# A change to a kernel

A Trainium2 kernel in raw Bass. Each change is traced through the code before it is run; then its result is given, and at the end why.

## The inputs

From the reference program:

~~~python
D_MODEL = 2048
BATCH = 1
SEQ = 256
DEPTH = 1
CHUNK = 64
PLE_DIM = 256
DN_HEADS = 16
DN_HEAD_DIM = 128
DN_WIDTH = DN_HEADS * DN_HEAD_DIM
SHORT_CONV = 4
CONV_CH = D_MODEL
CONV_KERNEL = 31
N_BRANCHES = 2
EPS = 1e-6
IN_SIZES = (3 * DN_WIDTH,
            DN_WIDTH,
            DN_HEADS,
            DN_HEADS,
            2 * CONV_CH,
            CONV_CH,
            N_BRANCHES * D_MODEL)
IN_COLS = sum(IN_SIZES)
N_HEADS = 16
QK_NOPE_DIM = 128
ROPE_DIM = 64
V_HEAD_DIM = 128
Q_LORA_RANK = 512
KV_LORA_RANK = 512
MLA_WIDTH = N_HEADS * V_HEAD_DIM
CONV_WIDTH = D_MODEL
CONV_K = 3
ROPE_THETA = 10000.0
RMS_EPS = 1e-6
BLOCK_Q = 128
IN_SPLIT = [
    Q_LORA_RANK,
    KV_LORA_RANK,
    ROPE_DIM,
    MLA_WIDTH,
    CONV_WIDTH,
    CONV_WIDTH,
    CONV_WIDTH,
    CONV_WIDTH,
    D_MODEL,
    D_MODEL,
]
IN_TOTAL = sum(IN_SPLIT)
_drawn_inputs = setup_inputs
def setup_inputs(seed=0):
    out = dict(first_inputs(seed))
    for name, value in second_inputs(seed + 1).items():
        if name != "x":
            out[name + "_2"] = value
    return out
def setup_inputs(seed=0):
    import zlib
    import numpy as np
    out = dict(_drawn_inputs(seed))
    spreads = {}
    factors = {'b_gate': 8.0,
     'b_dw': 2.892,
     'ln_b': 6.536,
     'pre_norm_g_2': 2.822,
     'q_a_norm_g_2': 8.0,
     'kv_a_norm_g_2': 8.0,
     'post_norm_g_2': 5.432}
    for name, (base, spread) in spreads.items():
        noise = np.random.default_rng([zlib.crc32(name.encode()), seed]).standard_normal(out[name].shape)
        drawn = base * np.exp(spread * noise) if base else spread * noise
        out[name] = __import__('jax').numpy.asarray(drawn.astype(out[name].dtype))
    for name, factor in factors.items():
        out[name] = (out[name] * factor).astype(out[name].dtype)
    return out
~~~

## The kernel

This version passes the check below. Parts that the changes do not touch are left out, as marked.

~~~python
from contextlib import ExitStack
import concourse.bass as bass
from concourse import mybir
ALU = mybir.AluOpType
ACT = mybir.ActivationFunctionType
AX = mybir.AxisListType
F32 = mybir.dt.float32
F32R = mybir.dt.float32r
I32 = mybir.dt.int32
P = 128
TOK = 256
TT = TOK // P
D = 2048
KT = D // P
NB = 512
NJ = D // NB
CT = NB // P
# ... lines 18 to 27 left out
HEADS, DK = 16, 128
SEQ_CHUNK = 64
GH = 4
TURNS = [h for m in range(GH // 2) for h in (m, m + GH // 2)]
TAPS = 31
LEVELS = 5
NCH = TOK // SEQ_CHUNK
SCAN = 2 * (NCH - 1)
CHUNK_ROWS = [slice(c * SEQ_CHUNK, (c + 1) * SEQ_CHUNK) for c in range(TOK // 2 // SEQ_CHUNK)]
SHORT = 4
# ... lines 38 to 65 left out
R_DW, R_BDW, R_LNG, R_LNB, R_GPRE, R_GPRE2, R_CW2, R_SC = 0, 31, 32, 33, 34, 35, 36, 40
N_ROWS = R_SC + 3 * SHORT
# ... lines 68 to 84 left out
ROW_SLOT = P // KT
SLOT_GAINS, SLOT_SC = R_LNG // ROW_SLOT, R_SC // ROW_SLOT
N_GAINS = R_CW2 + 3 - R_LNG
SLOTS = SLOT_SC + 2
AT_ROWS2 = N_ROWS % ROW_SLOT * KT
# ... lines 90 to 95 stand in the diff
LN_SILU, LN_GATE, LN_HI, LN_LO = (9, 15, 19, 23), (10, 16, 19, 24), (11, 17, 20, 25), (14, 18, 22, 26)
PARTS = 64 / D
class Phase:
    def __init__(self, k0, h0, b0, iters, halves, blocks):
        self.k0, self.h0, self.b0, self.iters = k0, h0, b0, iters
# ... lines 101 to 142 left out
class Chain:
    def __init__(self, eng, sem):
        self.eng, self.sem, self.n = eng, sem, 0
    def inc(self, ins):
        ins.then_inc(self.sem, 1)
        self.n += 1
    def wait(self, lag=0):
        if self.n > lag:
            self.eng.wait_ge(self.sem, self.n - lag)
    def link(self, ins):
        self.inc(ins)
        self.wait()
    def step(self):
        self.eng.sem_inc(self.sem, 1)
        self.n += 1
        self.wait()
# ... lines 159 to 163 left out
def build_layer(nc, t, out):
# ... lines 165 to 167 left out
    def sem(name):
        if name not in sems:
            sems[name] = ctx.enter_context(nc.semaphore(name))
        return sems[name]
# ... lines 172 to 189 left out
    with ctx:
# ... lines 191 to 195 left out
        lvl = sb("lvl", [P, LEVELS, SEQ_CHUNK])
        m1u = sb("m1u", [P, SEQ_CHUNK])
        tri_c, ident_c = sb("tri_c", [P, SEQ_CHUNK]), sb("ident_c", [P, SEQ_CHUNK])
        ones_mean = sb("ones_mean", [P, P])
        pc = sb("pc", [P, KT, N_ROWS])
# ... lines 201 to 256 left out
        with ExitStack() as st:
            s1 = lambda n, shape, dt=F32: sb(n, shape, dt, st)
            praw = s1("praw", [P, TT, NB])
            cpad = s1("cpad", [P, GH, SHORT - 1 + TOK])
            cy = s1("cy", [P, GH, TOK])
            cth = s1("cth", [P, TT, NB])
            qtok, qd = s1("qtok", [P, TT, GH, DK]), s1("qd", [P, TT, GH, DK])
            ktok, kb = s1("ktok", [P, TT, GH, DK]), s1("kb", [P, TT, GH, DK])
            kbe, ke = s1("kbe", [P, TT, GH, DK]), s1("ke", [P, TT, GH, DK])
            vb = s1("vb", [P, TT, GH, DK])
            sz = s1("sz", [P, TT, GH, DK])
            wq4 = s1("wq4", [P, 3, GH, SHORT])
# ... lines 269 to 274 left out
            decT, xs, bf, uinv, tinv = [s1(n, [P, TT, GH, SEQ_CHUNK]) for n in ("decT", "xs", "bf", "uinv", "tinv")]
            qkT = s1("qkT", [P, TT, GH, SEQ_CHUNK])
            state = s1("state", [P, GH, DK])
            oh, ol = s1("oh", [P, GH, TOK], F32R), s1("ol", [P, GH, TOK], F32R)
            gm, us, wT, otok, osq = xs, qd, kbT, qT, kT
        with ExitStack() as st:
            gy = sb("gy", [P, TT, D], F32, st)
# ... lines 282 to 330 left out
        acc_free = [sem("acc0_free"), sem("acc1_free")]
        def used(ph, hl, i=0):
# ... lines 333 to 424 left out
        def _(pool):
# ... lines 426 to 430 left out
            pool.sem_inc(sem("mask_ready"), 1)
            c.link(g.memset(neg_half[:], -0.5))
            def rsqrt(dst, src, scale, ready, value, post=None, half=None, square=None):
                pool.wait_ge(ready, value)
# ... lines 435 to 442 left out
                pool.sem_inc(sem("rstd_ready"), 1)
# ... lines 444 to 464 left out
            pool.sem_inc(sem("mask_ready"), 1)
# ... lines 466 to 483 left out
            c.wait()
            pool.sem_inc(sem("mask_ready"), 1)
            def bias(i):
                pool.dma_start(bgt[:, 0, :], t["b_gate"][0, bass.ds(i * NB, NB)].partition_broadcast(P)).then_inc(sem("bias_landed"), 16)
                pool.dma_start(bgt[:, 1, :], t["b_gate"][0, bass.ds(i * NB + D, NB)].partition_broadcast(P)).then_inc(sem("bias_landed"), 16)
# ... lines 489 to 520 left out
            def columns_k(i, first):
# ... lines 522 to 527 left out
                pool.sem_inc(sem("cols_ready"), 1)
            def delta_norm(d):
# ... lines 530 to 533 left out
                pool.sem_inc(sem("o_rstd"), 1)
            def delta_out(d):
                pool.wait_ge(sem("oT_lo"), 2 * (d + 1))
# ... lines 537 to 610 left out
            pool.sem_inc(sem("mask_ready"), 1)
            rsqrt(stat[:, 48:50], stat[:, 44:46], 1.0 / LORA, acc_free[0], freed(PH["QA"], 0))
            rsqrt(stat[:, 50:52], stat[:, 46:48], 1.0 / LORA, acc_free[1], freed(PH["KVA"], 0))
            pool.sem_inc(sem("ost_free"), 1)
            pool.sem_inc(sem("ct_free"), 1)
            c.restart()
            for i in range(NJ):
                pool.wait_ge(sem("ost_ready"), i + 1)
                c.step()
                pool.dma_start(o_dram[bass.ds(i, 1)].rearrange("a p n -> p (a n)"), ost[:].rearrange("p t h d -> p (t h d)")).then_inc(sem("o_out"), 16)
                pool.wait_ge(sem("o_out"), i * 16 + 16)
                pool.sem_inc(sem("ost_free"), 1)
                pool.wait_ge(sem("c_lo"), i + 1)
                c.step()
                for n, r in enumerate((r1h, r1l)):
                    pool.dma_start(cT_dram[n, bass.ds(i, 1)].rearrange("a p n -> p (a n)"),
                                   r[:, 2 * CT:3 * CT].rearrange("p a b -> p (a b)")).then_inc(sem("cT_out"), 16)
                pool.wait_ge(sem("cT_out"), i * 32 + 32)
                pool.sem_inc(sem("ct_free"), 1)
# ... lines 630 to 643 left out
        def _(act):
# ... lines 645 to 655 left out
            def sig(ins, name, value):
                ins.then_inc(sem(name), 1)
                act.wait_ge(sem(name), value)
# ... lines 659 to 667 left out
            def x_hi(m):
                stationary_hi(r1h, 2 * m, m % 4, [pc[:, 2 * m + q, R_GPRE:R_GPRE + 1] for q in range(2)],
# ... lines 670 to 679 left out
            def decays_softplus():
# ... lines 681 to 685 left out
                act.sem_inc(sem("table_ready"), 1)
            def decays_exp():
# ... lines 688 to 691 left out
                act.sem_inc(sem("table_ready"), 1)
            def decays_kend():
                act.wait_ge(sem("prep_ready"), PREP_KEND)
                c.link(A(kend[:], kend[:], ACT.Exp))
                act.sem_inc(sem("table_ready"), 1)
            def rope_sines():
# ... lines 698 to 700 left out
                act.sem_inc(sem("table_ready"), 1)
# ... lines 702 to 709 left out
            def upad_copy(i):
# ... lines 711 to 713 left out
                const = lambda a, r: pc[:, bass.ds(i * CT + a, 1), r:r + 1].rearrange("p a n -> p (a n)")
# ... lines 715 to 719 left out
            def gate_tanh(kind, tile, ph, bl, i, value):
                act.wait_ge(acc_free[kind], freed(ph, bl, i))
                sig(A(tile[:], tile[:], ACT.Tanh, scale=0.5), f"gate{kind}_ready", value)
# ... lines 723 to 795 left out
            def own(ph, hl, i, first):
                for n, (evac, _, pad, (_, conv_end), silu, back) in enumerate(OWN):
                    if hl == back + 1 and n < 2:
                        dst = (qtok, ktok)[n]
# ... lines 800 to 804 left out
                        sig(A(cy[:].rearrange("p h n -> p (h n)"), dst[:].rearrange("p t h d -> p (t h d)"), ACT.Square),
                            "qk_sq", i * 2 + (n + 1))
                for n, (evac, _, pad, (_, conv_end), silu, back) in enumerate(OWN):
# ... lines 808 to 813 left out
                    if hl == pad:
                        act.wait_ge(sem("ch_tr"), i * 3 + (n + 1))
                        act.wait_ge(sem("conv4_done"), i * 3 + (n + 1))
                        b = OWN_BANKS[n]
                        c.inc(nc.scalar.copy(cpad[:, 0:2, SHORT - 1:], X[:, b].rearrange("p (a b) -> p a b", a=2)))
                        sig(nc.scalar.copy(cpad[:, 2:4, SHORT - 1:], X[:, b + 1].rearrange("p (a b) -> p a b", a=2)),
                            "cpad_ready", i * 3 + (n + 1))
                    if hl == silu and n < 2:
                        act.wait_ge(sem("conv4_done"), i * 3 + (n + 2))
                        if n:
                            act.wait_ge(sem("tok_tr"), i * 2 + n)
                        sig(A(cth[:].rearrange("p t n -> p (t n)"), cy[:].rearrange("p h n -> p (h n)"), ACT.Tanh, scale=0.5),
# ... lines 826 to 832 stand in the diff
                        for h in range(GH):
                            ins = A(cy[:, h], cpad[:, h, 0:TOK], ACT.Copy, scale=wq4[:, n, h, 0:1])
                            if h < GH - 1:
                                c.inc(ins)
                        sig(ins, "tap0_ready", n + 1)
# ... lines 838 to 845 left out
            def delta(hl, dv):
                if hl == 1:
                    bank_copies(kT, (0, 1), "kT_tr", dv, "kT_ready")
                if hl == 2:
                    act.wait_ge(sem("decay_done"), dv(1, 1))
# ... lines 851 to 862 stand in the diff
                        ins = A(vb[:, x, h], X[:, 1, h * DK:(h + 1) * DK], ACT.Copy, scale=dcol[:, 6, x, h:h + 1])
                        if h < GH - 1:
                            c.inc(ins)
                    sig(ins, "vb_ready", dv(2, x + 1))
                if hl == 5:
                    act.wait_ge(sem("tinv_tr"), dv(1, 1))
                    sig(nc.scalar.copy(tinv[:].rearrange("p t h i -> p (t h i)"), X[:, 2]), "tinv_ready", dv(1, 1))
                if hl == 16:
                    bank_copies(us, (0, 1), "uw_done", dv, "uw_ready", 4)
                    for n, r in enumerate(CHUNK_ROWS):
                        act.wait_ge(sem("uw_done"), dv(4, TT + n + 1))
                        sig(nc.scalar.copy(wT[:, :, :, r].rearrange("p t h i -> p (t h) i"), X[:, 2 + n].rearrange("p (m i) -> p m i", i=SEQ_CHUNK)),
                            "uw_ready", dv(4, TT + n + 1))
                if hl in (18, 20, 22, 24):
# ... lines 877 to 879 left out
                    for h in (0, GH // 2):
                        ins = nc.scalar.copy(otok[rows, x, h:h + GH // 2].rearrange("p h d -> p (h d)"), X[out_rows[h], 1, h * DK:(h + GH // 2) * DK])
# ... lines 882 to 884 left out
                    c.wait()
# ... lines 886 to 895 left out
                if hl == 30:
                    act.wait_ge(sem("oT_tr"), dv(1, 1))
                    for q in range(2):
                        sig(A(oh[:, 2 * q:2 * q + 2], X[:, q].rearrange("p (a b) -> p a b", a=2), ACT.Copy, scale=pc2[:, R2_DN:R2_DN + 1]),
                            "oT_hi", dv(2, q + 1))
            ph = PH["QKVZ"]
            def ln_value(step):
# ... lines 903 to 907 left out
                for a in (2 * n % CT, 2 * n % CT + 1):
                    kt = CT * q + a
                    if n < 2:
                        ins = A(lnsq[:, a], y[:, kt], ACT.Identity, scale=pc[:, kt, R_LNG:R_LNG + 1], bias=pc[:, kt, R_LNB:R_LNB + 1])
# ... lines 912 to 959 left out
            def transposed_hi(banks, dst, tr, tr_value, name, value, scale):
                act.wait_ge(sem(tr), tr_value)
                for q in range(2):
                    sig(A(dst(q), X[:, banks[q]].rearrange("p (a b) -> p a b", a=2), ACT.Copy, scale=scale), name, value - 1 + q)
# ... lines 964 to 1002 left out
            def projected(n):
# ... lines 1004 to 1006 left out
                c.wait()
# ... lines 1008 to 1048 left out
            def first_hi(x):
# ... lines 1050 to 1053 left out
                for kt in range(CT):
                    cols = slice(x * P, (x + 1) * P)
                    ins = A(r2h[:, kt, cols], X[:, kt // 2, kt % 2 * TOK + x * P:kt % 2 * TOK + (x + 1) * P], ACT.Copy, scale=pc[:, kt, R_GPRE2:R_GPRE2 + 1])
# ... lines 1057 to 1195 left out
        def _(dve):
            c = Chain(dve, sem("dve_order"))
            V = nc.vector
            TC2 = TT * GH
            def sig(ins, name, value):
                ins.then_inc(sem(name), 1)
                dve.wait_ge(sem(name), value)
# ... lines 1203 to 1211 left out
            def over(ap, n):
                return ap.unsqueeze(2).to_broadcast([P, ap.shape[1], n])
            def rep(ap, n):
                return ap.unsqueeze(1).to_broadcast([P, n, ap.shape[1]])
            th = lambda tile: tile[:].rearrange("p t h d -> p (t h) d")
            col = lambda k: dcol[:, k].rearrange("p t h -> p (t h)")
            flat = lambda tile: tile[:].rearrange("p a b -> p (a b)")
            banks = lambda b: X[:, b:b + 2].rearrange("p b (h d) -> p (b h) d", h=GH)
            chunks = lambda b: X[:, b].rearrange("p (m d) -> p m d", d=SEQ_CHUNK)
            def gated(dst, tanh, s, done, free):
                dve.wait_ge(w_used, done)
                for x in range(TT):
                    V.scalar_tensor_tensor(dst(x), tanh(x), 1.0, acc[:, s, x], ALU.add, ALU.mult).then_inc(acc_free[s], 1)
                dve.wait_ge(acc_free[s], free)
            dve.sem_inc(lo_ready, LO_CREDIT)
            c.inc(V.memset(upad[:, :, 0:TAPS - 1], 0.0))
            c.wait()
            dve.sem_inc(sem("conv_done"), 1)
# ... lines 1230 to 1235 left out
            sig(V.tensor_tensor(stat[:, 0:2], stat[:, 40:42], stat[:, 42:44], ALU.add), "square_ready", SQ_X)
            dve.wait_ge(sem("rows_tr"), TR_GAINS)
            c.link(V.tensor_copy(pc[:, :, R_LNG:R_LNG + N_GAINS], X[:, 3, 0:N_GAINS * KT].rearrange("p (r k) -> p k r", k=KT)))
            dve.sem_inc(sem("prep_ready"), 1)
# ... lines 1240 to 1242 left out
            def rope_angles():
# ... lines 1244 to 1248 left out
                c.link(V.tensor_scalar(f(1), f(0), 1.0 / TWO_PI, MAGIC, ALU.mult, ALU.add))
                c.link(V.tensor_scalar(f(1), f(1), -MAGIC, None, ALU.add))
                c.link(V.scalar_tensor_tensor(f(2), f(1), -TWO_PI_1, f(0), ALU.mult, ALU.add))
                c.link(V.scalar_tensor_tensor(f(2), f(1), -TWO_PI_2, f(2), ALU.mult, ALU.add))
                c.link(V.scalar_tensor_tensor(f(2), f(1), -TWO_PI_3, f(2), ALU.mult, ALU.add))
                c.link(V.tensor_scalar(f(2), f(2), PI_BELOW, -PI_BELOW, ALU.min, ALU.max))
                dve.sem_inc(sem("prep_ready"), 1)
            def rope_cosines():
# ... lines 1257 to 1259 left out
                c.link(V.tensor_scalar(ct, ct, -2.0, 1.0, ALU.mult, ALU.add))
            def columns():
                dve.wait_ge(sem("rows_tr"), TR_ROWS)
                c.inc(V.tensor_copy(pc[:, :, 0:R_LNG], X[:, 0, 0:R_LNG * KT].rearrange("p (r k) -> p k r", k=KT)))
                c.inc(V.tensor_copy(pc[:, :, R_SC:N_ROWS], X[:, 1, 0:(N_ROWS - R_SC) * KT].rearrange("p (r k) -> p k r", k=KT)))
                c.link(V.tensor_copy(pc2[:], X[:, 1, (N_ROWS - R_SC) * KT:(N_ROWS - R_SC) * KT + N_ROWS2]))
                c.inc(V.tensor_scalar(pc[:, :, R_DW:R_DW + TAPS], pc[:, :, R_DW:R_DW + TAPS], 0.5, None, ALU.mult))
                c.inc(V.tensor_scalar(lnh[:], pc[:, :, R_LNG:R_LNG + 2], 0.5, None, ALU.mult))
                c.link(V.tensor_scalar(pc2[:, R2_DN:R2_DN + 1], pc2[:, R2_DN:R2_DN + 1], 0.5, None, ALU.mult))
                dve.sem_inc(sem("prep_ready"), 1)
            def stationary_lo(hi, lo, kt, src, gain, ready, value):
                dve.wait_ge(sem(ready), value)
# ... lines 1272 to 1277 left out
            def x_lo(m):
                sig(stationary_lo(r1h, r1l, 2 * m, X[:, m % 4], lambda kt: pc[:, kt, R_GPRE:R_GPRE + 1], "op_hi", 2 * OP_HT + m + 1), "op_lo", 2 * OP_HT + m + 1)
# ... lines 1280 to 1290 left out
            def decays_in():
# ... lines 1292 to 1296 left out
                c.link(V.tensor_tensor(a_in, ba[:, :, HEADS:2 * HEADS], rep(ba_const[:, 1, :], TT), ALU.add))
# ... lines 1298 to 1300 left out
                dve.sem_inc(sem("prep_ready"), 1)
            def decays_log():
                dve.wait_ge(sem("table_ready"), TABLE_SOFTPLUS)
                c.link(V.tensor_scalar(beta[:], ba_tmp[:, 0], 0.5, 0.5, ALU.mult, ALU.add))
                c.inc(V.tensor_scalar(hbeta[:], beta[:], 0.5, None, ALU.mult))
                c.link(V.tensor_tensor(ba_tmp[:, 5], ba_tmp[:, 5], ba_tmp[:, 4], ALU.add))
                c.link(V.scalar_tensor_tensor(glog[:], ba_tmp[:, 5], -1.0, rep(ba_const[:, 0, :], TT), ALU.mult, ALU.mult))
                dve.sem_inc(sem("prep_ready"), 1)
            def decays_end():
# ... lines 1310 to 1314 left out
                dve.sem_inc(sem("prep_ready"), 1)
            def glu(ph, bl, i, sg_free, value):
                dve.wait_ge(acc_free[0], sg_free)
                if value is not None:
                    dve.wait_ge(sem("uT_tr"), value)
                gated(lambda x: u[:, x], lambda x: sg[:, x], 1, used(ph, 8 * bl + 7, i), freed(ph, bl, i))
            def gate_bias(kind, ph, bl, i, value):
                dve.wait_ge(sem("bias_landed"), 32 * value)
                dve.wait_ge(w_used, used(ph, 8 * bl + 7, i))
                for x in range(TT):
                    V.tensor_tensor((gtA, gtB)[kind][:, x], acc[:, kind, x], bgt[:, kind, :], ALU.add).then_inc(acc_free[kind], 1)
            def tap(k, cur, src, w, out):
                c.wait(tap.apart - 1)
                win = src[..., k:k + TOK]
                c.inc(V.scalar_tensor_tensor(out if k == TAPS - 1 else cur, win, w[:, k:k + 1], cur, ALU.mult, ALU.add))
            def conv_steps(steps, slot, first, last):
                n, m = len(steps), last - first + 1
                if first <= slot <= last:
                    for k, a, i in steps[n * (slot - first) // m:n * (slot - first + 1) // m]:
                        tap(k, ycur[:, a], upad[:, a], pcw[:, a, :], y[:, bass.ds(i * CT + a, 1)].rearrange("p a n -> p (a n)"))
# ... lines 1335 to 1357 left out
            with dve.Fori(0, ph.iters) as i:
                steps = [(k, a, i) for k in range(1, TAPS) for a in range(CT)]
                tap.apart = CT
                for hl in range(ph.hn):
                    ahead(ph, hl, i)
                    if hl == 0:
                        c.link(V.tensor_copy(pcw[:], pc[:, bass.ds(i * CT, CT), 0:TAPS + 1]))
# ... lines 1365 to 1370 left out
                    conv_steps(steps, hl, 4, 31)
                c.wait()
                dve.sem_inc(sem("conv_done"), 1)
# ... lines 1374 to 1376 left out
            LAST = NJ - 1
            steps = [(k, a, LAST) for k in range(1, TAPS) for a in range(CT)]
            tap.apart = CT
            for hl in range(ph.hn):
                ahead(ph, hl)
                if hl == 0:
                    c.link(V.tensor_copy(pcw[:], pc[:, LAST * CT:, 0:TAPS + 1]))
# ... lines 1384 to 1390 left out
                conv_steps(steps, hl, 4, 44)
# ... lines 1392 to 1397 left out
            row4 = rep(rows[:], CT)
# ... lines 1399 to 1405 left out
            for hl in range(ph.hn):
# ... lines 1407 to 1409 left out
                conv_steps(steps, 16 + hl, 4, 44)
                if 16 + hl == 44:
                    c.wait()
                    dve.sem_inc(sem("conv_done"), 1)
                if hl == LN_MEAN + 2:
# ... lines 1415 to 1443 stand in the diff
                    if hl == back + 2 and n < 2:
# ... lines 1445 to 1468 stand in the diff
                if hl == 3:
                    dve.wait_ge(sem("B_done"), dv(1, 1))
                    dve.wait_ge(sem("decT_ready"), dv(1, 1))
                    sig(V.tensor_tensor(th(bf), chunks(2), th(decT), ALU.mult), "bf_ready", dv(1, 1))
                    c.inc(V.tensor_tensor(th(decT), th(decT), rep(tri_c[:], TC2), ALU.mult))
                    c.link(V.tensor_tensor(th(xs), th(bf), rep(m1u[:], TC2), ALU.mult))
                    sig(V.tensor_tensor(th(uinv), rep(ident_c[:], TC2), th(xs), ALU.subtract), "uinv_ready", dv(1, 1))
                if hl == 4:
                    dve.wait_ge(sem("qdT_tr"), dv(1, 1))
                    sig(V.tensor_copy(th(qdT), banks(2)), "qdT_ready", dv(1, 1))
                if hl == 5:
                    dve.wait_ge(sem("qk_done"), dv(1, 1))
                    sig(V.tensor_tensor(th(qkT), chunks(0), th(decT), ALU.mult), "qkT_ready", dv(1, 1))
                def v_silu(x):
                    dve.wait_ge(sem("cth_ready"), dv(3, 3))
                    at = slice(x * P, (x + 1) * P)
                    v = flat(cth).rearrange("p (h n) -> p h n", h=GH)[:, :, at]
                    sig(V.scalar_tensor_tensor(v, v, 1.0, cy[:, :, at], ALU.add, ALU.mult), "v_ready", dv(2, x + 1))
                for l in range(LEVELS):
                    if hl == 6 + 2 * l:
                        dve.wait_ge(sem("lx_done"), dv(LEVELS, l + 1))
                        sig(V.tensor_tensor(th(xs), chunks(0), rep(lvl[:, l, :], TC2), ALU.mult), "xs_ready", dv(LEVELS, l + 1))
                    if hl == 7 + 2 * l:
                        dve.wait_ge(sem("ly_done"), dv(LEVELS, l + 1))
                        s = 4 << l
                        late = lambda ap: ap.rearrange("p m (b s) -> p (m b) s", s=s)[:, :, s // 2:]
                        early = lambda ap: ap.rearrange("p m (b s) -> p (m b) s", s=s)[:, :, 0:s // 2]
                        ins = V.tensor_tensor(late(th(uinv)), late(th(uinv)), late(chunks(0)), ALU.subtract)
                        if l < LEVELS - 1:
                            c.inc(ins)
# ... lines 1499 to 1506 stand in the diff
                        dve.wait_ge(sem("scan_done"), dv(SCAN, 2 * n))
                        for h in (0, GH // 2):
                            v = us[rows, x, h:h + GH // 2].rearrange("p h d -> p (h d)")
                            ins = V.tensor_tensor(v, v, X[out_rows[h], 0, h * DK:(h + GH // 2) * DK], ALU.subtract)
                            if h == 0:
                                c.inc(ins)
                        sig(ins, "scan_ready", dv(SCAN, 2 * n))
                        c.wait()
                    if hl == 18 + 2 * n and n < NCH - 1:
# ... lines 1516 to 1518 left out
                        else:
                            for h in range(GH):
                                ins = V.scalar_tensor_tensor(state[:, h], state[:, h], degl[:, x, n % 2, h:h + 1],
                                                             X[:, 0, h * DK:(h + 1) * DK], ALU.mult, ALU.add)
                                if h < GH - 1:
                                    c.inc(ins)
                            sig(ins, "scan_ready", dv(SCAN, 2 * n + 1))
                            c.wait()
                if hl == 25:
                    dve.wait_ge(sem("o_sq"), dv(2, 1))
                    sig(V.tensor_reduce(col(11), th(osq), AX.X, ALU.add), "o_square", dv(1, 1))
# ... lines 1530 to 1536 stand in the diff
                                                   oh[:, 2 * q:2 * q + 2].bitcast(F32), ALU.mult, ALU.subtract), "oT_lo", dv(2, q + 1))
            dve.wait_ge(sem("gate_out"), 32 * NJ)
            dve.wait_ge(sem("mask_ready"), MASK_LVL)
            c.link(V.memset(cpad[:, :, 0:SHORT - 1], 0.0))
            dve.sem_inc(sem("conv4_done"), 1)
            for hl in range(ph.hn):
# ... lines 1543 to 1553 left out
                if hl == 4:
# ... lines 1555 to 1557 left out
                    c.wait()
                    dve.sem_inc(sem("once_ready"), 1)
                if hl in LN_NORM:
                    ln_norm(LN_NORM.index(hl))
                if hl in LN_SILU:
                    q = LN_SILU.index(hl)
                    dve.wait_ge(sem("ln_value"), 2 * CT * (q + 1))
                    sig(V.scalar_tensor_tensor(q4(y, q), lnt[:], 1.0, lnsq[:], ALU.add, ALU.mult), "ln_silu", q + 1)
# ... lines 1566 to 1584 left out
            def branch_b(j):
                dve.wait_ge(sem(f"tile_landed{j % 2}"), 16 * (j // 2 + 1))
                gated(lambda x: gy[:, x, j * NB:(j + 1) * NB], lambda x: gth[j % 2][:, x].rearrange("p h d -> p (h d)"),
                      j % 2, used(ph, 8 * j + 7), freed(ph, j))
                dve.sem_inc(sem("gy_ready"), 1)
            for hl in range(ph.hn):
                ahead(ph, hl)
                delta(hl, dv)
                if hl and hl % 8 == 0:
                    branch_b(hl // 8 - 1)
            branch_b(NJ - 1)
            def merge(j):
                dve.wait_ge(sem(f"tile_landed{j % 2}"), 16 * (j // 2) + 48)
                gated(lambda x: mtmp[:, x], lambda x: gth[j % 2][:, x].rearrange("p h d -> p (h d)"), j % 2,
                      used(PH["YA"], 8 * j + 7), freed(PH["YA"], j))
                sig(V.tensor_tensor(mtmp, mtmp, gy[:, :, j * NB:(j + 1) * NB], ALU.add), "m_ready", OP_M + j + 1)
            def merged_lo(hi, lo, j, base):
                for q in range(2):
# ... lines 1603 to 1616 left out
            def mix_gain(j):
                js = slice(j * NB, (j + 1) * NB)
                dve.wait_ge(acc_free[j % 2], freed(PH["MIX"], j))
                c.link(V.tensor_tensor(mix[:, :, js], mix[:, :, js], rep(gpost[:, js], TT), ALU.mult))
# ... lines 1621 to 1633 left out
            sig(V.tensor_reduce(stat[:, 4:6], squares(16), AX.X, ALU.add), "square_ready", SQ_MIX)
# ... lines 1635 to 1639 left out
            def residual(j):
                js = slice(j * NB, (j + 1) * NB)
                dve.wait_ge(sem(f"tile_landed{j % 2}"), 64 + 16 * (j // 2 + 1))
                c.inc(V.scalar_tensor_tensor(mix[:, 0, js], mix[:, 0, js], stat[:, 6:7], xres[:, j % 2, 0], ALU.mult, ALU.add))
                sig(V.scalar_tensor_tensor(mix[:, 1, js], mix[:, 1, js], stat[:, 7:8], xres[:, j % 2, 1], ALU.mult, ALU.add), "op_ready", j + 1)
# ... lines 1645 to 1657 left out
            def ple(j):
                js = slice(j * NB, (j + 1) * NB)
                dve.wait_ge(sem("tanh_ready"), TANH_PLE + j + 1)
                for x in range(TT):
                    V.scalar_tensor_tensor(e[:, x, js], pth[:, x], 1.0, e[:, x, js], ALU.add, ALU.mult).then_inc(acc_free[j % 2], 1)
                dve.wait_ge(acc_free[j % 2], freed(ph, j))
                dve.sem_inc(sem("ple_gated"), 1)
            gained = lambda j: e[:, :, j * NB:(j + 1) * NB] if j < NJ - 1 else xres[:, 0]
            def ple_gain(j):
                js = slice(j * NB, (j + 1) * NB)
                c.link(V.tensor_tensor(gained(j), e[:, :, js], rep(gple[:, js], TT), ALU.mult))
# ... lines 1669 to 1681 left out
            def ple_last(x):
# ... lines 1683 to 1686 left out
                V.scalar_tensor_tensor(e[:, x, last], pth[:, x], 1.0, e[:, x, last], ALU.add, ALU.mult).then_inc(acc_free[1], 1)
                dve.wait_ge(acc_free[1], freed(ph, NJ - 1) - (TT - 1) + x)
                dve.sem_inc(sem("tile0_dve") if x == 0 else sem("ple_gated"), 1)
            def last_gain(x):
                c.link(V.tensor_tensor(xres[:, 0, x], e[:, x, last], gple[:, last], ALU.mult))
            def row_sum(x):
                dve.wait_ge(sem("row_sq"), ROWS_PLE - TT + x + 1)
                sig(V.tensor_reduce(stat[:, 8 + x:9 + x], squares(24)[:, x:x + 1], AX.X, ALU.add), "square_ready", SQ_PLE + x)
            def x2_part(x, j):
                js = slice(j * NB, (j + 1) * NB)
                return V.scalar_tensor_tensor(mix[:, x, js], gained(j)[:, x], stat[:, 10 + x:11 + x], mix[:, x, js], ALU.mult, ALU.add)
# ... lines 1698 to 1700 left out
            def first_lo(x):
                for kt in range(CT):
# ... lines 1703 to 1708 left out
                    ins = V.scalar_tensor_tensor(r2l[:, kt, cols], X[:, kt // 2, kt % 2 * TOK + x * P:kt % 2 * TOK + (x + 1) * P],
                                                 pc[:, kt, R_GPRE2:R_GPRE2 + 1], r2h[:, kt, cols].bitcast(F32), ALU.mult, ALU.subtract)
# ... lines 1711 to 1716 left out
            def h2_lo(j):
                lo_block(r2h, r2l, j, lambda kt: pc[:, kt, R_GPRE2:R_GPRE2 + 1], OP_H2)
# ... lines 1719 to 1734 left out
            def rope(x1, x2, dst, cos, sin, t1, t2):
# ... lines 1736 to 1740 left out
                c.link(V.tensor_tensor(dst[..., ROPE // 2:], t1, t2, ALU.add))
            def scaled(tile, at, rstd_value, value):
                dve.wait_ge(sem("rstd_ready"), rstd_value)
                c.inc(V.tensor_scalar(tile[:, 0], tile[:, 0], stat[:, at:at + 1], None, ALU.mult))
                sig(V.tensor_scalar(tile[:, 1], tile[:, 1], stat[:, at + 1:at + 2], None, ALU.mult), "op_ready", OP_LAT - OP_X1 + value)
            gain = lambda kt: pc2[:, kt:kt + 1]
            for hl in range(PH["QA"].hn):
# ... lines 1748 to 1754 left out
                if hl == 7:
                    dve.wait_ge(sem("row_sq"), ROWS_PLE + TT * NJ)
                    sig(V.tensor_reduce(stat[:, 12:14], squares(32), AX.X, ALU.add), "square_ready", SQ_X2)
# ... lines 1758 to 1782 left out
            def conv_branch(i):
                dve.wait_ge(sem("bz_tr"), i + 1)
                c.wait()
# ... lines 1786 to 1788 left out
                dve.sem_inc(sem("c_ready"), 1)
# ... lines 1790 to 1792 left out
            for i in range(ph.iters):
                for hl in range(ph.hn):
# ... lines 1795 to 1805 left out
                    if hl == 5:
# ... lines 1807 to 1811 left out
                        dve.sem_inc(sem("qr_ready"), 1)
# ... lines 1813 to 1835 left out
                    if hl in (27, 28):
                        dve.wait_ge(sem("u2_ready"), i + 1)
                        steps = [(k, a) for k in range(TAPS2) for a in range(CT)]
                        for k, a in steps[6 * (hl - 27):6 * (hl - 26)]:
                            c.wait(CT - 1)
                            win, w = u2pad[:, a, k:k + TOK], wc2[:, a, k:k + 1]
# ... lines 1842 to 1896 left out
            def out_gain(j):
                js = slice(j * NB, (j + 1) * NB)
                dve.wait_ge(acc_free[j % 2], freed(PH["OUT"], j))
                c.link(V.tensor_tensor(outst[:, :, js], outst[:, :, js], rep(gpost2[:, js], TT), ALU.mult))
# ... lines 1901 to 1909 left out
            def last_gain(x):
                js = slice((NJ - 1) * NB, NJ * NB)
                dve.wait_ge(acc_free[1], freed(ph, NJ - 1) - (TT - 1) + x)
                sig(V.tensor_reduce(stat[:, 60 + x:61 + x], squares(52)[:, x:x + 1], AX.X, ALU.add), "square_ready", SQ_OUT + x)
                c.link(V.tensor_tensor(outst[:, x, js], outst[:, x, js], gpost2[:, js], ALU.mult))
            def finished(x, j):
                js = slice(j * NB, (j + 1) * NB)
                sig(V.scalar_tensor_tensor(outst[:, x, js], outst[:, x, js], stat[:, 62 + x:63 + x], x2r[:, x, js], ALU.mult, ALU.add),
# ... lines 1918 to 1930 left out
        def _(pe):
# ... lines 1932 to 1985 left out
            pe.sem_inc(w_used, HL)
# ... lines 1987 to 2052 left out
            def part_sums(tile, kt):
                r = CHUNK_ROWS[kt % 2]
                return T.matmul(X[r, 0, 0:TOK], ones_mean[:, 0:SEQ_CHUNK], tile, start=kt < 2, stop=kt >= KT - 2)
# ... lines 2056 to 2071 left out
            def own(ph, hl, i):
                for n, (_, to_channels, _, _, _, back) in enumerate(OWN):
# ... lines 2074 to 2078 left out
                    if hl == back and n < 2:
                        pe.wait_ge(sem("s_ready"), i * 2 + (n + 1))
                        pf = cth[:].rearrange("p a b -> p (a b)")
                        for x in range(TT):
                            for h in range(GH):
                                ins = T.transpose(X[:, 2 + x, h * DK:(h + 1) * DK], pf[:, h * TOK + x * P:h * TOK + (x + 1) * P], ident[:])
                        ins.then_inc(sem("tok_tr"), 1)
            PAIRS = [(x, h) for x in range(TT) for h in range(GH)]
            def per_chunk(bank, lhsT, rhs):
                for m, (x, h) in enumerate(PAIRS):
                    for r in CHUNK_ROWS:
                        ins = T.matmul(X[r, bank, m * SEQ_CHUNK:(m + 1) * SEQ_CHUNK], lhsT(x, h, r), rhs(x, h, r), start=True, stop=True)
# ... lines 2091 to 2095 left out
            def per_head_tr(bank, src, name=None):
                for x, h in PAIRS:
                    ins = T.transpose(X[:, bank + x, h * P:(h + 1) * P], src[:, x, h], ident[:])
                    if name is not None and h == GH - 1:
                        ins.then_inc(sem(name), 1)
# ... lines 2101 to 2106 stand in the diff
                    per_head_tr(2, kb).then_inc(sem("kbT_tr"), 1)
                if hl == 1:
                    pe.wait_ge(sem("kT_ready"), dv(2, 2))
                    pe.wait_ge(sem("gm_ready"), dv(1, 1))
                    T.matmul(X[:, 0], strict_lo[:], gm[:].rearrange("p t h i -> p (t h i)"), start=True, stop=True).then_inc(sem("decay_done"), 1)
# ... lines 2112 to 2114 left out
                if hl == 3:
                    pe.wait_ge(sem("decT_ready"), dv(1, 1))
                    pe.wait_ge(sem("q_scaled"), dv(1, 1))
                    per_head_tr(0, qtok, "qT_tr")
                    pe.wait_ge(sem("bf_ready"), dv(1, 1))
                    per_head_tr(2, qd).then_inc(sem("qdT_tr"), 1)
# ... lines 2121 to 2126 left out
                for l in range(LEVELS):
# ... lines 2128 to 2134 left out
                    if hl == 6 + 2 * l:
                        pe.wait_ge(sem("xs_ready"), dv(LEVELS, l + 1))
                        ins = per_chunk(0, rows_of(xs), rows_of(uinv))
                        if l < LEVELS - 1:
                            if hl == 10 and i is not None:
# ... lines 2140 to 2147 stand in the diff
                    for h in range(GH):
                        at = h * TOK + x * P
                        ins = T.transpose(X[:, 1, h * DK:(h + 1) * DK], cth[:].rearrange("p a b -> p (a b)")[:, at:at + P], ident[:])
                    ins.then_inc(sem("v_tr"), 1)
                if hl == 15:
# ... lines 2153 to 2160 left out
                    for m, (x, h) in enumerate(PAIRS):
                        for n, r in enumerate(CHUNK_ROWS):
                            ins = T.matmul(X[:, 2 + n, m * SEQ_CHUNK:(m + 1) * SEQ_CHUNK], kbe[r, x, h], uinv[r, x, h], start=True, stop=True)
                            if (x, h) == PAIRS[-1]:
                                ins.then_inc(sem("uw_done"), 1)
                for n in range(NCH):
                    x, (rows, out_rows) = n // 2, scan_rows(n)
                    hs = [slice(h * DK, (h + 1) * DK) for h in range(GH)]
# ... lines 2169 to 2457 left out
~~~

## The check

Each version is built for the chip and then run in the instruction-level simulator with its race detector on. The run must end, and the outputs must be finite and agree with the reference within bounds. A version can fail by a data race, a semaphore race, a deadlock, NaN or inf, wrong values, a read of memory that it has not written, or a refusal by the build. The simulator fills memory that was never written with NaN and refuses most reads of bytes that still belong to an earlier tile.

## Change 1, to the kernel above

~~~diff
--- before.py
+++ after.py
@@ -90,6 +90,7 @@
 R2_QA, R2_KV, R2_DN, N_ROWS2 = 0, 4, 8, 9
 OWN = ((8, 9, 10, (11, 14), 15, 16), (16, 18, 19, (20, 22), 23, 24), (24, 25, 26, (27, 29), 30, 31))
 OWN_BANKS = (2, 2, 0)
+V_CONV = (4, 8)
 LN_MEAN = 29
 LN_NORM = (5, 6, 7, 8)
 LN_VALUE = (6, 6, 7, 8, 9, 10, 11, 12, 16, 16, 17, 18, 19, 20, 21, 22)
@@ -826,7 +827,7 @@
                             "cth_ready", i * 3 + (n + 1))
             def first_taps(hl):
                 for n, (_, _, _, (conv, _), _, _) in enumerate(OWN):
-                    if hl == conv - 1:
+                    if hl == conv - 1 and n < 2:
                         act.wait_ge(sem("once_ready"), ONCE_TAPS)
                         if n:
                             act.wait_ge(sem("qk_square"), n)
@@ -851,12 +852,12 @@
                     sig(A(decT[:].rearrange("p t h i -> p (t h i)"), X[:, 0], ACT.Exp), "decT_ready", dv(1, 1))
                 if hl == 4:
                     bank_copies(qT, (0, 1), "qT_tr", dv, "qT_ready")
-                if hl == 4:
+                if hl == 9:
                     act.wait_ge(sem("conv4_done"), dv(3, 4))
                     sig(A(cth[:].rearrange("p t n -> p (t n)"), cy[:].rearrange("p h n -> p (h n)"), ACT.Tanh, scale=0.5),
                         "cth_ready", dv(3, 3))
-                if hl in (8, 10):
-                    x = (hl - 8) // 2
+                if hl in (12, 14):
+                    x = (hl - 12) // 2
                     act.wait_ge(sem("v_tr"), dv(2, x + 1))
                     act.wait_ge(sem("cols_ready"), dv(1, 1))
                     for h in range(GH):
@@ -1415,29 +1416,33 @@
                     ln_centered(0)
             c.restart()
             ph = PH["QKVZ"]
+            def short_conv(hl, n, conv, conv_end, value, tap0):
+                if hl == conv:
+                    dve.wait_ge(sem("cpad_ready"), value)
+                    if tap0:
+                        dve.wait_ge(sem("tap0_ready"), n + 1)
+                steps, m = [(k, h) for k in range(tap0, SHORT) for h in range(GH)], conv_end - conv + 1
+                for k, h in steps[len(steps) * (hl - conv) // m:len(steps) * (hl - conv + 1) // m]:
+                    c.wait(GH - 1)
+                    win, w = cpad[:, h, k:k + TOK], wq4[:, n, h, k:k + 1]
+                    if k == 0:
+                        c.inc(V.tensor_scalar(cy[:, h], win, w, None, ALU.mult))
+                    else:
+                        c.inc(V.scalar_tensor_tensor(cy[:, h], win, w, cy[:, h], ALU.mult, ALU.add))
+                if hl == conv_end:
+                    c.wait()
+                    dve.sem_inc(sem("conv4_done"), 1)
             def own(ph, hl, i, tap0=0):
+                if hl == 26:
+                    c.link(V.tensor_copy(wq4[:, 2], pc[:, bass.ds(i * GH, GH), R_SC + 2:N_ROWS:3]))
                 if hl == 0:
-                    for n in range(3):
+                    for n in range(2):
                         c.link(V.tensor_copy(wq4[:, n], pc[:, bass.ds(i * GH, GH), R_SC + n:N_ROWS:3]))
                     if tap0:
                         dve.sem_inc(sem("once_ready"), 1)
                 for n, (_, _, _, (conv, conv_end), silu, back) in enumerate(OWN):
-                    if hl == conv:
-                        dve.wait_ge(sem("cpad_ready"), i * 3 + (n + 1))
-                        if tap0:
-                            dve.wait_ge(sem("tap0_ready"), n + 1)
-                    if conv <= hl <= conv_end:
-                        steps, m = [(k, h) for k in range(tap0, SHORT) for h in range(GH)], conv_end - conv + 1
-                        for k, h in steps[len(steps) * (hl - conv) // m:len(steps) * (hl - conv + 1) // m]:
-                            c.wait(GH - 1)
-                            win, w = cpad[:, h, k:k + TOK], wq4[:, n, h, k:k + 1]
-                            if k == 0:
-                                c.inc(V.tensor_scalar(cy[:, h], win, w, None, ALU.mult))
-                            else:
-                                c.inc(V.scalar_tensor_tensor(cy[:, h], win, w, cy[:, h], ALU.mult, ALU.add))
-                    if hl == conv_end:
-                        c.wait()
-                        dve.sem_inc(sem("conv4_done"), 1)
+                    if conv <= hl <= conv_end and n < 2:
+                        short_conv(hl, n, conv, conv_end, i * 3 + (n + 1), tap0)
                     if hl == silu and n < 2:
                         dve.wait_ge(sem("cth_ready"), i * 3 + (n + 1))
                         sig(V.scalar_tensor_tensor(flat(cth), flat(cth), 1.0, flat(cy), ALU.add, ALU.mult), "s_ready", i * 2 + (n + 1))
@@ -1445,24 +1450,26 @@
                         dve.wait_ge(sem("qk_sq"), i * 2 + (n + 1))
                         sig(V.tensor_reduce(col(8 + n), cy[:].rearrange("p a n -> p (a n)").rearrange("p (m d) -> p m d", d=DK), AX.X, ALU.add),
                             "qk_square", i * 2 + (n + 1))
-                if hl == 31:
+                if hl == 29:
                     dve.wait_ge(sem("cols_ready"), i + 1)
                     sig(V.tensor_tensor(th(ktok), th(ktok), over(col(2), DK), ALU.mult), "ktok_ready", i + 1)
                     sig(V.tensor_tensor(th(kb), th(ktok), over(col(3), DK), ALU.mult), "kb_ready", i + 1)
+                if hl == 31:
+                    sig(V.tensor_tensor(th(gm), rep(tri_c[:], TC2), over(col(7), SEQ_CHUNK), ALU.mult), "gm_ready", i + 1)
+                    c.link(V.tensor_tensor(th(qtok), th(qtok), over(col(0), DK), ALU.mult))
             def z_silu(ph, i):
                 dve.wait_ge(sem("tanh_ready"), i + (TANH_Z + 1))
                 gated(lambda x: sz[:, x].rearrange("p h d -> p (h d)"), lambda x: sz[:, x].rearrange("p h d -> p (h d)"), 1, used(ph, 31, i), freed(ph, 3, i))
             def delta(hl, dv):
                 if hl == 0:
-                    sig(V.tensor_tensor(th(gm), rep(tri_c[:], TC2), over(col(7), SEQ_CHUNK), ALU.mult), "gm_ready", dv(1, 1))
+                    sig(V.tensor_tensor(th(qd), th(qtok), over(col(1), DK), ALU.mult), "q_scaled", dv(1, 1))
                 if hl == 2:
-                    c.link(V.tensor_tensor(th(qtok), th(qtok), over(col(0), DK), ALU.mult))
-                    sig(V.tensor_tensor(th(qd), th(qtok), over(col(1), DK), ALU.mult), "q_scaled", dv(1, 1))
-                if hl == 8:
                     c.inc(V.tensor_tensor(th(kbe), th(ktok), over(col(4), DK), ALU.mult))
-                if hl == 10:
+                if hl == 2:
                     sig(V.tensor_tensor(th(ke), th(ktok), over(col(5), DK), ALU.mult), "k_scaled", dv(1, 1))
                     c.wait()
+                if V_CONV[0] <= hl <= V_CONV[1]:
+                    short_conv(hl, 2, *V_CONV, dv(3, 3), 0)
                 if hl == 1:
                     dve.wait_ge(sem("kbT_tr"), dv(1, 1))
                     sig(V.tensor_copy(th(kbT), banks(2)), "kbT_ready", dv(1, 1))
@@ -1499,8 +1506,8 @@
                             ins = V.tensor_tensor(early(th(tinv)), early(th(tinv)), early(chunks(2)), ALU.subtract)
                         sig(ins, "inv_ready", dv(LEVELS, l + 1))
                         c.wait()
-                if hl in (6, 7):
-                    v_silu(hl - 6)
+                if hl in (10, 11):
+                    v_silu(hl - 10)
                 for n in range(NCH):
                     x, (rows, out_rows) = n // 2, scan_rows(n)
                     if hl == 17 + 2 * n and n:
@@ -1530,7 +1537,7 @@
                 if hl == 28:
                     dve.wait_ge(sem("o_sq"), dv(2, 2))
                     sig(V.tensor_tensor(th(otok), th(otok), th(sz), ALU.mult), "o_gated", dv(1, 1))
-                if hl == 31:
+                if hl == 30:
                     for q in range(2):
                         dve.wait_ge(sem("oT_hi"), dv(2, q + 1))
                         sig(V.scalar_tensor_tensor(ol[:, 2 * q:2 * q + 2], X[:, q].rearrange("p (a b) -> p a b", a=2), pc2[:, R2_DN:R2_DN + 1],
@@ -2101,6 +2108,9 @@
                 return ins
             def delta(hl, dv, i=None):
                 if hl == 0:
+                    if dv(2, 0):
+                        pe.wait_ge(sem("oT_hi"), dv(2, 0))
+                        pe.wait_ge(sem("oT_lo"), dv(2, 0))
                     pe.wait_ge(sem("ktok_ready"), dv(1, 1))
                     per_head_tr(0, ktok, "kT_tr")
                     pe.wait_ge(sem("kb_ready"), dv(1, 1))
@@ -2140,8 +2150,8 @@
                                 pe.wait_ge(sem("cpad_ready"), i * 3 + 1)
                             ins = per_chunk(2, rows_of(uinv), rows_of(xs))
                         ins.then_inc(sem("ly_done"), 1)
-                if hl in (7, 9):
-                    x = (hl - 7) // 2
+                if hl in (11, 13):
+                    x = (hl - 11) // 2
                     pe.wait_ge(sem("v_ready"), dv(2, x + 1))
                     if x:
                         pe.wait_ge(sem("vb_ready"), dv(2, x))
~~~

### Trace

1. Hunks, in order.
- `V_CONV = (4, 8)` is a new constant.
- ACT `first_taps` drops n = 2, so `tap0_ready` gets 2 increments.
- ACT `delta`: the v tanh into `cth` moves from slot 4 to 9, and the `vb` copies out of bank 1 move from 8/10 to 12/14.
- DVE: `short_conv` is factored out, with n = 2 run in `delta` slots 4 to 8. `wq4[:, 2]` is loaded at `own` slot 26, `ktok`/`kb` scaling moves from 31 to 29, and `gm` and the `qtok` scaling move to `own` 31. `qd` moves to `delta` 0, `kbe`/`ke` to 2.
- DVE: `v_silu` moves to 10/11, and `ol` from 31 to 30.
- PE: `delta` slot 0 waits on `oT_hi`/`oT_lo`; the v transposes move to 11/13.

2. Tap 0 for v. Could DVE still wait for a third `tap0_ready`? The call passes `tap0` as 0: `short_conv(hl, 2, *V_CONV, dv(3, 3), 0)`. No wait occurs, and k = 0 is a `tensor_scalar` that writes `cy`. All 16 steps run: over five slots the bounds are 0, 3, 6, 9, 12, 16. Step (k, h) depends on the one four increments earlier, and `c.wait(GH - 1)` leaves at most three outstanding. Other `c.inc` calls between slots only raise the count. This closes.

3. Weights. `own` slot 0 now writes `wq4[:, 0:2]`, while v reads `wq4[:, 2]` in slots 4 to 8 of the next trip. That column was written at slot 26 with `c.link`, and the next write is again at 26, after the conv's closing `c.wait()`. No column is overwritten while needed.

4. `conv4_done` counts. The credit is 1. For i = 0: q makes 2, k makes 3. ACT's v pad at slot 26 waits for 3 and passes. v makes 4 at `delta` slot 8 of the next trip, and ACT's tanh waits for `dv(3, 4)` = 4. For i = 1 the q pad at slot 10 waits for 3+1 = 4, so `cpad` is rewritten only after v has read it. The q tanh waits for 5, which is v then q. For i = 3 the v pad waits for 12 = 1+9+2, and the trailing `delta` reaches 13. `cth_ready` keeps the order q, k, v.

5. `cy` between uses. The k squares in `cy` are reduced at `own` slot 26 with `sig`, which waits, so v's conv may overwrite them at slot 4. ACT reads `cy` at 9 and DVE at 10 and 11. The next q conv begins in slot 11, and its four k = 0 steps rewrite all heads. Would `v_silu(1)` in the same slot see q's data? That depends on whether `delta` precedes `own` in a slot; the loop body is left out. The earlier code gives evidence: it signalled `ktok_ready` in `own` 31 and read banks 0 and 1 for `ol` in `delta` 31, and PE slot 0 overwrote those banks after `ktok_ready` with no printed `oT_lo` wait. That is safe if `delta` comes first. With that order `v_silu(1)` precedes the q taps, and its `sig` waits for completion.

6. `cth`. The v tanh is written at 9, DVE rewrites the halves at 10/11, PE transposes at 11/13, and ACT waits for `v_tr` at 12/14. ACT's q tanh overwrites `cth` only at slot 15, after the second `v_tr`. Ordered.

7. Bank 1. The x = 1 transpose at slot 13 waits for `vb_ready` of x = 0, which ACT signals in slot 12. The level products printed use banks 0 and 2. PE slot 15 takes bank 1 for `us`; its waits are left out, but `us` is made from `vb`, whose second half comes from ACT slot 14, four slots later than before yet still earlier. There is no cycle: PE 11 needs DVE 10, which needs ACT 9, which needs DVE 8.

8. Earlier `ktok_ready`. Could PE overwrite banks 0 and 1 before ACT and DVE have read the output transposes? The new waits are `dv(2, 0)` on both `oT_hi` and `oT_lo`: 0 on the first trip, 2 on the next, 6 in the trailing `delta`. All reads of the preceding group are covered. Each semaphore is raised by one engine and only grows.

9. Removed wait. v's conv used to make DVE wait for `cpad_ready` at 27, before `o_gated` at 28; PE's output transposes then use banks 0 and 1, which ACT's v pad reads at 26. Is that link lost? DVE slot 28 still waits for ACT's `o_sq` value `dv(2, 2)`, which comes after Pool's `o_rstd` from the slot 25 reduce. The line that issues it is left out; if it follows ACT's slot 26 copies, the read is still ordered, since the Trainium skill's PSUM page calls ScalarE's queue strict FIFO. No printed line contradicts this.

10. Hang at `own` 29. DVE waits for `cols_ready` before `ol` at 30. `columns_k` takes the `qk_square` of slot 26, already issued. It would hang only if Pool ran `delta_out`, which waits for `oT_lo`, ahead of `columns_k`; that loop is left out and nothing printed says so.

11. Aliases. `gm` is `xs`, whose last level ended by slot 15. `qd` is `us`: at `delta` 0 the former scan is finished, since its outputs passed through `o_sq` and DVE slots 25 and 28. `ke` at slot 2 follows the former scan, and `kbe` the former slot 15 products. `q_scaled` follows the linked `qtok` scaling. `dcol[:, 6]` is read later, in slots 12/14; Pool's rewrite and its guard are left out.

12. Weighing. No certain fault was found. The riskiest access is `v_silu(1)` reading `cy` in slot 11, closed by `delta` preceding `own`, then the bank 0/1 reads closed by the new `oT_lo` wait. The forecast is a pass, with residual doubt in the unseen `o_sq` placement and Pool columns.

Verdict before the run: it passes the check (chance of passing: 69 in 100).

### Result

The version failed with a data race.

~~~text
RaceCondition: Single-core race (core 0)
WRITE(gy) without proper synchronization with prior op READ(cy) which is Activation instruction #650, but this WRITE is only synchronized with Activation instructions through #648.
Prior Instruction I-2740 : ACT Activation wait:S[conv4_done]>=13 out=[dt.float32@cth_set:[[1024, 128], [1, 1024]]] in=[dt.float32@cy_set:[[1024, 128], [1, 1024]], 0, 0.5, 0] func=ActivationFunctionType.Tanh  update:S[cth_ready]++1
Current Instruction I-6557 : DVE TensorScalarPtr out=[dt.float32@gy_set+2048:[[4096, 128], [1, 512]]] in=[dt.float32@qtok_set+512:[[1024, 128], [1, 512]], 1, dt.float32@acc_set+512:[[2048, 128], [1, 512]]] op0=AluOpType.add reverse0=False op1=AluOpType.mult reverse1=False apply_transpose=False is_tensor_scalar_addr=False is_scalar_tensor_tensor=True is_tensor_tensor_scan=False negate_second_output=False  update:S[acc0_free]++1
~~~

## Trying a fix

The message names two accesses: DVE I-6557 writes `gy_set+2048`, which is `branch_b(0)` with x = 1, and the prior access is ACT #650, the v tanh reading `cy` after `conv4_done` 13. DVE knows ACT only through #648. `gy` and `cy` come from successive scopes. With a common base, `cy` covers about words 2060 to 3083 after `praw` (1024) and `cpad` (1036), so `gy` words 2048 to 2559 reach it. The trailing loop runs `branch_b(0)` right after `delta(8)`. The change set this off by moving the tanh to slot 9 and `v_silu` to 10 and 11. A repair must end all v reads of `cy` within `delta(8)`. Delaying `branch_b(0)` would also delay `gy_ready`, whose waiters are left out; a shorter conv leaves it in place. `V_CONV = (4, 6)` allows tanh at 7 and silu at 7 and 8.

~~~diff
--- before.py
+++ after.py
@@ -91,5 +91,5 @@
 OWN = ((8, 9, 10, (11, 14), 15, 16), (16, 18, 19, (20, 22), 23, 24), (24, 25, 26, (27, 29), 30, 31))
 OWN_BANKS = (2, 2, 0)
-V_CONV = (4, 8)
+V_CONV = (4, 6)
 LN_MEAN = 29
 LN_NORM = (5, 6, 7, 8)
@@ -853,5 +853,5 @@
                 if hl == 4:
                     bank_copies(qT, (0, 1), "qT_tr", dv, "qT_ready")
-                if hl == 9:
+                if hl == 7:
                     act.wait_ge(sem("conv4_done"), dv(3, 4))
                     sig(A(cth[:].rearrange("p t n -> p (t n)"), cy[:].rearrange("p h n -> p (h n)"), ACT.Tanh, scale=0.5),
@@ -1507,6 +1507,6 @@
                         sig(ins, "inv_ready", dv(LEVELS, l + 1))
                         c.wait()
-                if hl in (10, 11):
-                    v_silu(hl - 10)
+                if hl in (7, 8):
+                    v_silu(hl - 7)
                 for n in range(NCH):
                     x, (rows, out_rows) = n // 2, scan_rows(n)
~~~

All 16 conv steps still run, with bounds 0, 5, 10, 16. `v_silu(0)` makes DVE wait for the tanh, and `v_silu(1)` completes in `delta(8)` before `branch_b(0)` writes. Semaphore counts and their order stay the same. ACT slot 7 needs DVE slot 6, and DVE slot 7 needs ACT slot 7, so no cycle is visible. The remaining risk is a second fault that the first hid, in the left-out scheduling of tile loads, Pool columns or output copies. Chance of passing: 77 in 100.

The patched version passed the check.

The run confirms that the reported race is gone; the patched version was not run on a chip. The patch cures the fault: the v tanh and both `v_silu` calls have finished reading `cy` by the end of `delta(8)`. "A repair must end all v reads" there holds only while `branch_b(0)` stays in slot 8. It gives up part of the change: v's conv has three slots, not five, and tanh and silu come earlier. No run tested one hunk alone.

## Why change 1 failed

The rule is that bytes handed to a tensor of a later scope may be written only after the last read of the earlier tensor. The Trainium skill's overview has the engines run in parallel and synchronize only through semaphores, so a chip is harmed too: even if Tanh won, DVE's own order overwrites part of `cy` before `v_silu` reads it (not run). Before the change, Tanh at 4 and `v_silu` at 6 and 7 protected these lines.

The trace in hindsight. Step 5 followed `cy` only to "The next q conv begins in slot 11", the next writer inside the main loop. It assumed that no other name writes those bytes after the last trip. Step 4 did reach the trailing `delta` and its count of 13, but stopped at the semaphore value. No step visited `branch_b`.

The printed code shows `gy = sb("gy", [P, TT, D], F32, st)` in a stack opened after the one holding `cy`, and the trailing loop calling `branch_b(hl // 8 - 1)` right after `delta(hl, dv)`. Step 11 checked only aliases declared on one line, such as `gm` and `us`, and missed aliasing by allocation.

Step 6 has the same gap for `cth`, judged only against the next q tanh. The moved PE transposes of `cth` at 11 and 13 hold all the same: the patched version keeps them there and passed. Step 12's "No certain fault was found" falls with step 5, and so does its claim that the `cy` read is "closed by `delta` preceding `own`", which covers only the main loop.

To carry over. When reads of a buffer move to later slots, check the trailing pass as well as the loop: list every tensor allocated in a later scope over the same bytes, and check that its first write to those bytes is ordered after every moved read.
